# A change to a kernel

A Trainium2 kernel in Tile. Each change is traced through the code before it is run; then its result is given, and at the end why.

## The inputs

From the reference program:

~~~python
D_MODEL = 1024
BATCH = 1
SEQ = 512
DEPTH = 2
GRID_W = 64
CTX_LEN = 256
ROPE_BASE = 10000.0
EPS = 1e-6
N_MOD = 6
MLA_HEADS = 8
MLA_NOPE = 64
MLA_ROPE = 32
MLA_QK = MLA_NOPE + MLA_ROPE
MLA_V = 64
MLA_Q_RANK = 384
MLA_KV_RANK = 256
Q_BLOCK = 128
SWA_HEADS = 8
SWA_KV_HEADS = 2
SWA_GROUP = SWA_HEADS // SWA_KV_HEADS
SWA_DIM = 64
WINDOW = 128
WIN_BLOCK = 128
N_NEIGH = 2 * (WINDOW // WIN_BLOCK) + 1
D_MIX = MLA_HEADS * MLA_V + SWA_HEADS * SWA_DIM
Q_COLS = MLA_Q_RANK + SWA_HEADS * SWA_DIM
KV_COLS = MLA_KV_RANK + MLA_ROPE + 2 * SWA_KV_HEADS * SWA_DIM
D_IN = Q_COLS + KV_COLS
PEER_HEADS = 8
PEER_NKEYS = 128
PEER_EXPERTS = PEER_NKEYS * PEER_NKEYS
PEER_DQ = 256
PEER_DHALF = PEER_DQ // 2
PEER_TOPK = 16
PEER_CHUNK = 128
kernel_name = "hymba_mla_swa_peer_dit_block"
_drawn_inputs = setup_inputs
def setup_inputs(seed: int = 0) -> dict:
    key = jax.random.key(seed)
    ks = jax.random.split(key, 24)
    f32 = jnp.float32
    def nrm(k, shape, s):
        return s * jax.random.normal(k, shape, f32)
    L, D = DEPTH, D_MODEL
    return {
        "x": nrm(ks[0], (BATCH, SEQ, D), 1.0),
        "c": nrm(ks[1], (BATCH, D), 1.0),
        "ctx": nrm(ks[2], (BATCH, CTX_LEN, D), 1.0),
        "c_ctx": nrm(ks[3], (D,), 1.0),
        "ada_w": nrm(ks[4], (L, D, N_MOD * D), D ** -0.5),
        "ada_b": nrm(ks[5], (L, N_MOD * D), 0.01),
        "norm1_g": 1.0 + nrm(ks[6], (L, D), 0.02),
        "norm2_g": 1.0 + nrm(ks[7], (L, D), 0.02),
        "w_in": nrm(ks[8], (L, D, D_IN), D ** -0.5),
        "mla_qa_g": 1.0 + nrm(ks[9], (L, MLA_Q_RANK), 0.02),
        "mla_wuq": nrm(ks[10], (L, MLA_Q_RANK, MLA_HEADS * MLA_QK), MLA_Q_RANK ** -0.5),
        "mla_kva_g": 1.0 + nrm(ks[11], (L, MLA_KV_RANK), 0.02),
        "mla_wukv": nrm(ks[12], (L, MLA_KV_RANK, MLA_HEADS * (MLA_NOPE + MLA_V)), MLA_KV_RANK ** -0.5),
        "mla_qn_g": 1.0 + nrm(ks[13], (L, MLA_QK), 0.02),
        "mla_kn_g": 1.0 + nrm(ks[14], (L, MLA_QK), 0.02),
        "swa_qn_g": 1.0 + nrm(ks[15], (L, SWA_DIM), 0.02),
        "swa_kn_g": 1.0 + nrm(ks[16], (L, SWA_DIM), 0.02),
        "swa_sink": nrm(ks[17], (L, SWA_HEADS), 0.5),
        "w_out": nrm(ks[18], (L, D_MIX, D), D_MIX ** -0.5),
        "peer_wq": nrm(ks[19], (L, D, PEER_HEADS * PEER_DQ), D ** -0.5),
        "peer_keys": nrm(ks[20], (L, PEER_HEADS, 2, PEER_NKEYS, PEER_DHALF), PEER_DHALF ** -0.5),
        "peer_u": nrm(ks[21], (L, PEER_EXPERTS, D), D ** -0.5),
        "peer_v": nrm(ks[22], (L, PEER_EXPERTS, D), PEER_HEADS ** -0.5),
    }
def setup_inputs(seed=0):
    import zlib
    import numpy as np
    out = dict(_drawn_inputs(seed))
    spreads = {}
    factors = {'norm1_g': 5.046,
     'mla_qa_g': 7.436,
     'mla_kva_g': 4.186,
     'mla_qn_g': 8.0,
     'mla_kn_g': 8.0,
     'swa_qn_g': 6.959,
     'swa_kn_g': 6.882,
     'swa_sink': 8.0}
    for name, (base, spread) in spreads.items():
        noise = np.random.default_rng([zlib.crc32(name.encode()), seed]).standard_normal(out[name].shape)
        drawn = base * np.exp(spread * noise) if base else spread * noise
        out[name] = __import__('jax').numpy.asarray(drawn.astype(out[name].dtype))
    for name, factor in factors.items():
        out[name] = (out[name] * factor).astype(out[name].dtype)
    return out
~~~

## The kernel

This version passes the check below. Parts that the changes do not touch are left out, as marked.

~~~python
import math
from contextlib import ExitStack
import numpy as np
import concourse.bass as bass
import concourse.tile as tile
from concourse import mybir
from concourse._compat import with_exitstack
import concourse._compat as _compat
def _warn_once_fixed(msg, *args, **kwargs):
    kwargs.pop("level", None)
_compat.warn_once_per_call_stack = _warn_once_fixed
_compat.log.warn_once_per_call_stack = _warn_once_fixed
try:
    bass.log.warn_once_per_call_stack = _warn_once_fixed
except Exception:
    pass
F32 = mybir.dt.float32
F32R = mybir.dt.float32r
BF = mybir.dt.bfloat16
I32 = mybir.dt.int32
U32 = mybir.dt.uint32
AF = mybir.ActivationFunctionType
OP = mybir.AluOpType
AX = mybir.AxisListType
D = 1024
S = 512
C = 256
L = 2
P = 128
KC = D // P
H = 8
NOPE, ROPE, QK, VD = 64, 32, 96, 64
QR, KVR = 384, 256
SD = 64
NK = 128
TK = 16
NE = NK * NK
EPS = 1e-6
BIG = 1e30
PEXP = 3
DENSE = ((0, 1, 2), (1, 2))
QB = 2
GT = 8
AR = 1
GC = 16
V16 = 2
O2B = 4
ONACT = 2
ET = mybir.EngineType
MANUAL = {ET.PE, ET.DVE, ET.Activation, ET.Pool, ET.SP}
SHARE = ((0, 1), (0, 0, 1))
LAG = 4
LATE = (8, 16)
SPILL = (40, 0)
AHEAD = (0.46, 0.48)
PARTS = ((0, 0), (0, 1), (1, 0))
COLS = {"qa": (0, 384), "sq": (384, 512), "kva": (896, 288), "sk": (1184, 256)}
PAIRS = [(a, b) for a in range(TK) for b in range(TK) if (a + 1) * (b + 1) <= TK]
NP_ = len(PAIRS)
ROW0 = [float(sum(TK // (b + 1) for b in range(a))) for a in range(TK)]
BLOCKS = []
_o = 0
for _a in range(TK):
    _w = TK // (_a + 1)
    if BLOCKS and BLOCKS[-1][3] == _w:
        BLOCKS[-1][2] += 1
    else:
        BLOCKS.append([_o, _a, 1, _w])
    _o += _w
@with_exitstack
def body(ctx: ExitStack, tc: tile.TileContext, I, out):
    nc = tc.nc
    cst = ctx.enter_context(tc.tile_pool(name="cst", bufs=1))
    wts = ctx.enter_context(tc.tile_pool(name="wts", bufs=4))
    gat = ctx.enter_context(tc.tile_pool(name="gat", bufs=5))
    exp = ctx.enter_context(tc.tile_pool(name="exp", bufs=1))
    psv = ctx.enter_context(tc.tile_pool(name="psv", bufs=1, space=bass.MemoryType.PSUM))
    att = tmp = rou = sm = psb = psm = None
    def mm():
        return psm.tile([P, 512], F32, tag="m0", name="m0")
    def m1():
        return psm.tile([P, 512], F32, tag="m1", name="m1", bufs=2)
    q_ps = m1
    sc_ps = mm
    def big():
        return psb.tile([P, 1024], F32, tag="big", name="big")
    def acc_ps():
        return psv.tile([P, 512], F32, tag="acc", name="acc")
    def gv_tile(n):
        return gat.tile([P, n], F32, tag="gv", name="gv", bufs=5)
    def tm(tag, shape, dt=F32, bufs=1):
        return tmp.tile(list(shape), dt, tag=tag, name=tag, bufs=bufs)
    def ex(tag, shape, dt=F32, bufs=1):
        return exp.tile(list(shape), dt, tag=tag, name=tag, bufs=bufs)
    io = cst.tile([P, P], F32, name="io")
    nc.gpsimd.iota(io, pattern=[[1, P]], base=0, channel_multiplier=0, allow_small_or_imprecise_dtypes=True)
    pi = cst.tile([P, 1], F32, name="pi")
    nc.gpsimd.iota(pi, pattern=[[1, 1]], base=0, channel_multiplier=1, allow_small_or_imprecise_dtypes=True)
    ident = cst.tile([P, P], F32, name="ident")
    nc.vector.tensor_scalar(ident, io, pi, None, op0=OP.is_equal)
    identb = cst.tile([P, P], BF, name="identb")
    nc.vector.tensor_copy(identb, ident)
    mlo = cst.tile([P, P], BF, name="mlo")
    nc.vector.tensor_scalar(mlo, io, pi, -BIG, op0=OP.is_lt, op1=OP.mult)
    mhi = cst.tile([P, P], BF, name="mhi")
    nc.vector.tensor_scalar(mhi, io, pi, -BIG, op0=OP.is_gt, op1=OP.mult)
    eps_t = cst.tile([P, 1], F32, name="eps_t")
    nc.vector.memset(eps_t, EPS)
    NT = {"lat": S // P, "ctx": C // P}
    hcur = {}
    for st, src in (("ctx", I["ctx"]), ("lat", I["x"])):
        for i in range(NT[st]):
            hcur[st, i] = src[i * P:(i + 1) * P, :]
    def h_store(st, i, t, dst=None, q=nc.sync):
        if dst is None:
            dst = tc.dram_tile([P, D], F32, name=f"h_{st}{i}")
        q.dma_start(dst, t)
        hcur[st, i] = dst
    def h_load(st, i, tag="hld", bufs=2, q=nc.sync):
        t = tm(tag, (P, D), bufs=bufs)
        q.dma_start(t, hcur[st, i])
        return t
    cT = cst.tile([P, KC, 2], F32, name="cT")
    nc.sync.dma_start(cT, I["cT"])
    sT = cst.tile([P, KC, 2], F32, name="sT")
    nc.scalar.activation(sT, cT, AF.Silu)
    J = {"lat": 0, "ctx": 1}
    def big_w(src, cn):
        ws = []
        for c in range(src.shape[0] // (2 * P)):
            w = wts.tile([P, 2, 512], F32, tag="w4", name="w4")
            nc.sync.dma_start(w[:, :, :cn], src[c * 2 * P:(c + 1) * 2 * P].rearrange("(k p) n -> p k n", p=P))
            ws += [w[:, j, :] for j in range(2)]
        return ws
    gates = {(l, i): tc.dram_tile([2, D], F32, name=f"gate{l}{i}") for l in range(L) for i in (2, 5)}
    def ada_w(l, r, k):
        ws = []
        for i in range(2):
            w = wts.tile([P, 2, 512], F32, tag="w4", name="adaw")
            nc.sync.dma_start(w.rearrange("p j n -> p (j n)"),
                              I["ada_w"][l][k * P:(k + 1) * P, (2 * r + i) * D:(2 * r + i + 1) * D])
            ws += [w[:, j, :] for j in range(2)]
        return ws
    def ada_w_early(after):
        def load(l, r, k):
            ws = []
            for i in range(2):
                w = gv_tile(2 * 512).rearrange("p (j n) -> p j n", j=2)
                if after is not None and (r, k, i) == (0, 0, 0):
                    nc.vector.tensor_copy(w[:, 0, 0:1], after)
                nc.gpsimd.dma_start(w.rearrange("p j n -> p (j n)"),
                                    I["ada_w"][l][k * P:(k + 1) * P, (2 * r + i) * D:(2 * r + i + 1) * D])
                ws += [w[:, j, :] for j in range(2)]
            return ws
        return load
    def ada(l, m, early=None):
        for r in range(3):
# ... lines 158 to 176 left out
            for i in (2 * r, 2 * r + 1):
                t = cst.tile([P, KC, 2], F32, tag=f"mod{i}", name=f"mod{i}", bufs=2)
                j = 2 * (i % 2)
                nc.vector.tensor_copy(t.rearrange("p (j c) v -> p j c v", j=2), pv[:, j:j + 2, :, 0:2])
                if i in (1, 4):
                    g = cst.tile([P, KC], F32, tag=f"ng{i}", name=f"ng{i}")
# ... lines 183 to 186 left out
            yield
    def gate_row(t, l, i, st, n, q=nc.gpsimd):
        q.dma_start(t, gates[l, i][J[st]:J[st] + 1, n * 512:n * 512 + t.shape[1]].to_broadcast(list(t.shape)))
        return t
    def rstd_of(ss, n):
        nc.scalar.activation(ss, ss, AF.Sqrt, bias=eps_t, scale=1.0 / n)
        nc.vector.reciprocal(ss, ss)
        return ss
    def rms_rows(src, n, junk=None):
        if junk is None:
            junk = tm("upd", (P, D), BF)
        ss = sm.tile([P, 1], F32, tag="ss", name="ss")
        nc.scalar.activation(junk[:, :n], src, AF.Square, accum_out=ss)
        return rstd_of(ss, n)
    def diag(r):
        d = sm.tile([P, P], F32, tag="diag", name="diag", bufs=2)
        nc.vector.tensor_scalar(d, ident, r, None, op0=OP.mult)
        return d
    def modulated_T(dst, x, gm, sh, j):
        dg = diag(rms_rows(x, D))
        for half in range(2):
# ... lines 208 to 221 left out
    for t, w in (("m", ROPE), ("s", SD)):
        for f in ("cos_", "sin_"):
            trig[f + t] = cst.tile([P, S // P, w], F32, name=f + t)
            nc.sync.dma_start(trig[f + t], I[f + t])
    def layer_consts(l):
        k = {}
        n = 2 * QK + 2 * SD + H
        g = cst.tile([P, n], F32, tag="gains", name="gains")
# ... lines 230 to 234 left out
        cols = cst.tile([P, 9], F32, tag="gcols", name="gcols")
# ... lines 236 to 238 left out
        lat = cst.tile([P, 2], F32, tag="glat", name="glat")
# ... lines 240 to 244 left out
        ct, st = trig["cos_" + t][:, i], trig["sin_" + t][:, i]
# ... lines 246 to 253 left out
        gv = st.rearrange("p (x y q) -> p x y q", y=2, q=q)
# ... lines 255 to 260 left out
    def heads_ss(src, nh, w):
        sq = tm("pexp", (P, H * QK), bufs=PEXP)
        sqv = sq[:, :nh * w].rearrange("p (h w) -> p h w", w=w)
        nc.scalar.activation(sqv, src, AF.Square)
        ss = sm.tile([P, nh], F32, tag=f"hss{nh}", name="hss")
        nc.vector.reduce_sum(ss, sqv, axis=AX.X)
        return ss
    def low(ps, n):
        x = tm("lowr", (P, QR), bufs=2)
        dg = diag(rms_rows(ps[:, :n], n, x))
        nc.scalar.activation(x[:, :n], ps[:, :n], AF.Copy)
        return x, dg
    def low_rank(x, dg, n, gains, w2, bn):
# ... lines 274 to 285 left out
        return pb
    def heads_T(q, dst, cols, gain):
        for b in range(2):
            pt = m1()
            for h in range(4):
                nc.tensor.transpose(pt[:QK, h * P:(h + 1) * P], q[:, b * 4 + h, :], ident)
            nc.scalar.activation(dst[:, b * 4:(b + 1) * 4, cols], pt[:QK, :].rearrange("p (h t) -> p h t", t=P),
                                 AF.Copy, scale=gain[:QK])
    def fm_tile(name):
        return att.tile([P, KC, P], F32, tag="aT", name=name, bufs=3)
    def proj(aT, w, cn):
        ps = mm()
        for k in range(KC):
            nc.tensor.matmul(ps[:, :cn], aT[:, k, :], w[k][:, :cn],
                             start=(k == 0), stop=(k == KC - 1))
        return ps
    def in_w(l, grp):
        c0, cn = COLS[grp]
        return big_w(I["w_in"][l][:, c0:c0 + cn], cn), cn
    def project_kv(l, st, tiles, aT, K, kv):
# ... lines 306 to 308 left out
        for j in range(len(tiles)):
            ps = proj(aT[j], w, cn)
            krs = sm.tile([P, 1, ROPE], F32, tag="krs", name="krs", bufs=2)
# ... lines 312 to 314 left out
        for j, i in enumerate(tiles):
# ... lines 316 to 320 left out
            s1 = sm.tile([P, 1], F32, tag="ss", name="ss")
            j2 = sm.tile([P, ROPE], F32, tag="j2", name="j2", bufs=2)
# ... lines 323 to 353 left out
    def project_q(l, st, tiles, aT, K, qs):
        qT = [att.tile([QK, H, P], F32, tag="qT", name="qT", bufs=2) for _ in tiles]
        sqT = [att.tile([P, H // 2, P], F32, tag="sqT", name="sqT", bufs=2) for _ in tiles]
# ... lines 357 to 359 left out
        for c in range(QR // P):
            t = wts.tile([P, H * QK], F32, tag="w4", name="wuq")
# ... lines 362 to 397 left out
    def soft(ps, n, scale, sink):
        m = sm.tile([P, 1], F32, tag="mx", name="mx")
        nc.vector.reduce_max(m, ps[:, :n], axis=AX.X)
        nb = sm.tile([P, 1], F32, tag="nb", name="nb")
# ... lines 402 to 407 left out
        su = sm.tile([P, 1], F32, tag="su", name="su")
        nc.scalar.activation(e[:, :n], ps[:, :n], AF.Exp, bias=nb, scale=scale, accum_out=su)
        if sink is not None:
            es = sm.tile([P, 1], F32, tag="es", name="es")
# ... lines 412 to 414 left out
        d = sm.tile([P, P], F32, tag="dsu", name="dsu", bufs=3)
        nc.scalar.activation(d, ident, AF.Copy, scale=su)
        return e, d
    def pair_pv(pe, n, vof, dst):
        nb = n // P
        po = mm()[:, :P]
        for b0 in range(0, nb, 2):
            bn = min(2, nb - b0)
            pt = m1()
            for b in range(bn):
                for x in range(2):
                    nc.tensor.matmul(pt[:, (2 * b + x) * P:(2 * b + x + 1) * P],
                                     pe[x][0][:, (b0 + b) * P:(b0 + b + 1) * P], pe[x][1], start=True, stop=True)
            eT = tm("peT", (P, 4, P), bufs=3)
            dv = eT[:, :2 * bn, :].rearrange("p b t -> p (b t)")
            nc.scalar.activation(dv, pt[:, :2 * bn * P], AF.Copy)
            for b in range(bn):
                for x in range(2):
                    nc.tensor.matmul(po[x * VD:(x + 1) * VD, :], vof(x, b0 + b), eT[:, 2 * b + x, :],
                                     start=(b0 + b == 0), stop=(b0 + b == nb - 1))
        nc.scalar.activation(dst, po, AF.Copy)
    def attend(l, st, i, qT, sqT, K, kv):
        nk = C if st == "ctx" else C + S
        oT = fm_tile("oT")
        for c in range(H // 2):
            yield
            pe = []
            for h in (2 * c, 2 * c + 1):
                ps = big()
                for k0 in range(0, nk, 512):
                    n = min(512, nk - k0)
                    nc.tensor.matmul(ps[:, k0:k0 + n], qT[:, h, :], kv["kT"][:, h, k0:k0 + n],
                                     start=True, stop=True)
                pe.append(soft(ps, nk, QK ** -0.5, None))
            pair_pv(pe, nk, lambda x, kt: kv["v"][:, kt, (2 * c + x) * VD:(2 * c + x + 1) * VD],
                    oT[:, c, :])
        j0, j1 = (0, 0) if st == "ctx" else (max(0, i - 1), min(NT[st], i + 2))
        nk2 = C + (j1 - j0) * P
        for c in range(H // 2):
# ... lines 454 to 456 left out
            for x in range(2):
                hp = x * SD
                q = sqT[hp:hp + SD, c, :]
                ps = big()
                nc.tensor.matmul(ps[:, :C], q, kv["skT"][hp:hp + SD, g, :C], start=True, stop=True)
                for j in range(j0, j1):
                    dst = ps[:, C + (j - j0) * P:C + (j - j0 + 1) * P]
                    nc.tensor.matmul(dst, q, kv["skT"][hp:hp + SD, g, C + j * P:C + (j + 1) * P],
                                     start=True, stop=(j == i))
                    if j != i:
                        nc.tensor.matmul(dst, identb, mlo if j < i else mhi, start=False, stop=True)
                pe.append(soft(ps, nk2, SD ** -0.5, K["sink"][:, 2 * c + x:2 * c + x + 1]))
            pair_pv(pe, nk2, lambda x, kt: kv["sv"][:, kt if kt < 2 else kt + j0, g * SD:(g + 1) * SD],
                    oT[:, 4 + c, :])
        return oT
    def out_proj(l, tiles, oT, m):
        pb = [big() for _ in tiles]
        for n in range(2):
            w = big_w(I["w_out"][l][:, n * 512:(n + 1) * 512], 512)
            for p, o in zip(pb, oT):
                for k in range(KC):
                    nc.tensor.matmul(p[:, n * 512:(n + 1) * 512], o[:, k, :], w[k], start=(k == 0), stop=(k == KC - 1))
            yield
        res = []
        for p, (st, i) in zip(pb, tiles):
            h = h_load(st, i)
            for n in range(2):
                cs = slice(n * 512, (n + 1) * 512)
                gb = gate_row(rou.tile([P, 512], F32, tag="gate", name="gate"), l, 2, st, n, nc.sync)
                u = tm("upd", (P, 512))
                nc.vector.tensor_tensor(u, p[:, cs], gb, OP.mult)
                nc.vector.tensor_tensor(h[:, cs], h[:, cs], u, OP.add)
            h_store(st, i, h)
            bT = fm_tile("bT")
            modulated_T(bT, h, m[4], m[3], J[st])
            yield
            if st == "lat" and i in DENSE[l]:
                bd = tc.dram_tile([P, KC, P], F32, name=f"bT_{i}")
                nc.sync.dma_start(bd, bT)
            else:
                bt = tm("hld", (P, D), bufs=2)
                for half in range(2):
                    ps = m1()
                    for c in range(4):
                        nc.tensor.transpose(ps[:, c * P:(c + 1) * P], bT[:, half * 4 + c, :], ident)
                    nc.scalar.activation(bt[:, half * 512:(half + 1) * 512], ps, AF.Copy)
                bd = tc.dram_tile([P, D], F32, name=f"b_{st}{i}")
                nc.sync.dma_start(bd, bt)
            res.append((bT, bd))
        return res
    def route(l, bTs):
        res = [(exp.tile([P, 16, TK], F32, tag="v16", name="v16", bufs=V16),
                exp.tile([P, 16, TK], U32, tag="i16", name="i16", bufs=V16)) for _ in bTs]
        n = len(bTs)
        z = 4 // n
        def best(hp, keys, q):
            ps = sc_ps()
            for x in range(z):
                for t in range(n):
                    c = slice((x * n + t) * P, (x * n + t + 1) * P)
                    nc.tensor.matmul(ps[:, c], q[:, c], keys[:, (hp + x) % 4, :], start=True, stop=True)
            for x in range(z):
                for t, (v16, i16) in enumerate(res):
                    s = ps[:, (x * n + t) * P:(x * n + t + 1) * P]
                    v, ix = v16[:, hp + x], i16[:, hp + x]
                    r = rou.tile([P, NK], F32, tag="mrep", name="mrep", bufs=1)
                    nc.vector.max(v[:, 0:8], s)
                    nc.vector.max_index(ix[:, 0:8], v[:, 0:8], s)
                    nc.vector.match_replace(r, v[:, 0:8], s, -3e38)
                    nc.vector.max(v[:, 8:16], r)
                    nc.vector.max_index(ix[:, 8:16], v[:, 8:16], r)
        pend = None
        for hp in range(0, 16, z):
            if hp % 4 == 0:
                keys = rou.tile([P, 4, NK], F32, tag="keys", name="keys", bufs=2)
                nc.sync.dma_start(keys, I["keysT"][l][:, hp:hp + 4, :])
            ps = q_ps()
            for x in range(z):
                yield
                w = wts.tile([P, KC, P], F32, tag="w4", name="wq")
                nc.sync.dma_start(w, I["wq"][l][hp + x])
                for t, bT in enumerate(bTs):
                    for k in range(KC):
                        c = slice((x * n + t) * P, (x * n + t + 1) * P)
                        nc.tensor.matmul(ps[:, c], w[:, k, :], bT[:, k, :], start=(k == 0), stop=(k == KC - 1))
            if pend:
                best(*pend)
            q = rou.tile([P, 512], F32, tag="pq", name="pq", bufs=1)
            nc.scalar.activation(q, ps, AF.Copy)
            pend = (hp, keys, q)
        best(*pend)
        return res
    def fold16(x):
        for n in (1, 2, 4, 8):
            y = x.rearrange("p (a z) k -> p a z k", z=2 * n)
            nc.vector.tensor_tensor(y[:, :, 0], y[:, :, 0], y[:, :, n], OP.add)
        return x[:, 0]
    def choose(v16, i16, dn):
        vv = v16.rearrange("p (h s) k -> p h s k", s=2)
        cand = exp.tile([P, H, NP_], F32, tag="cand", name="cand")
        for o, a, na, w in BLOCKS:
            for x in range(na if w > 1 else 1):
                if w > 1:
                    d_ = cand[:, :, o + x * w:o + (x + 1) * w]
                    x0 = vv[:, :, 0, a + x:a + x + 1].to_broadcast([P, H, w])
                    x1 = vv[:, :, 1, 0:w]
                else:
                    d_ = cand[:, :, o:o + na]
                    x0 = vv[:, :, 0, a:a + na]
                    x1 = vv[:, :, 1, 0:1].to_broadcast([P, H, na])
                nc.vector.tensor_tensor(d_, x0, x1, OP.add)
        cv = exp.tile([P, H, TK], F32, tag="cv", name="cv")
        ci = exp.tile([P, H, TK], U32, tag="ci", name="ci")
        for h in range(H):
            if h % 4 == 0:
                yield
            c = cand[:, h, :]
            nc.vector.max(cv[:, h, 0:8], c)
            nc.vector.max_index(ci[:, h, 0:8], cv[:, h, 0:8], c)
            nc.vector.match_replace(c, cv[:, h, 0:8], c, -3e38)
            nc.vector.max(cv[:, h, 8:16], c)
            nc.vector.max_index(ci[:, h, 8:16], cv[:, h, 8:16], c)
        cb = exp.tile([P, TK, H], BF, tag="cb", name="cb")
        nc.vector.tensor_copy(cb, ci.rearrange("p h k -> p k h"))
        cb = cb.rearrange("p k h -> p (k h)")
        sb = exp.tile([P, 2, TK, H], BF, tag="sb", name="sb")
        nc.vector.tensor_copy(sb, i16.rearrange("p (h s) k -> p s k h", s=2))
        sd = exp.tile([P, 2, TK, H], BF, tag="sd", name="sd")
        nc.vector.tensor_copy(sd[:, :, 0], sb[:, :, 0])
        nc.vector.tensor_tensor(sd[:, :, 1:], sb[:, :, 1:], sb[:, :, :TK - 1], OP.subtract)
        m = exp.tile([P, TK, P], BF, tag="m16", name="m16")
        m4 = m.rearrange("p a (k h) -> p a k h", h=H)
        ij = exp.tile([P, 2, P], BF, tag="ij", name="ij")
        def look(x, steps, s_):
            for a in range(TK):
                nc.vector.tensor_scalar(m[:, a], x, steps[a], None, op0=OP.is_ge)
            nc.vector.tensor_tensor(m4, m4, sd[:, s_].unsqueeze(2).to_broadcast([P, TK, TK, H]), OP.mult)
            nc.vector.tensor_copy(ij[:, s_], fold16(m))
# ... lines 595 to 603 left out
        ef = exp.tile([P, P], F32, tag="ef" + dn, name="ef", bufs=2)
        nc.vector.scalar_tensor_tensor(ef, ij[:, 0], float(NK), ij[:, 1], op0=OP.mult, op1=OP.add)
        g = exp.tile([P, TK, H], F32, tag="g" + dn, name="g", bufs=2)
        ce = exp.tile([P, H, TK], F32, tag="ce", name="ce")
        nc.vector.tensor_tensor(ce, cv, cv[:, :, 0:1].to_broadcast([P, H, TK]), OP.subtract)
        nc.scalar.activation(ce, ce, AF.Exp)
        gs = exp.tile([P, H], F32, tag="gs", name="gs")
# ... lines 611 to 615 left out
    def behind(ins, gather):
        if free[0]:
            tc.add_manual_dep(ins.ins, gather.ins.name,
                              mybir.DependencyInfo(mybir.DependencyClass.NoSync, mybir.DependencyReason.DATA), reason="lag")
    def u_rows(l, ef, g, bd):
        bt = gat.tile([P, D], F32, tag="btok", name="btok", bufs=1)
        nc.gpsimd.dma_start(bt, bd)
        idx = exp.tile([P, P], I32, tag="idx", name="idx", bufs=2)
        nc.vector.tensor_copy(idx, ef)
        a = exp.tile([P, P], F32, tag="a", name="a", bufs=2)
        got = []
        def dot(k, t):
            return nc.vector.tensor_tensor_reduce(out=t, in0=t, in1=bt, scale=1.0, scalar=0.0,
                                                  op0=OP.mult, op1=OP.add, accum_out=a[:, k:k + 1])
        for k in range(P):
            t = gat.tile([P, D], F32, tag="gv", name="u", bufs=5)
            ins = nc.gpsimd.indirect_dma_start(out=t, out_offset=None, in_=I[f"u{l}"],
                                               in_offset=bass.IndirectOffsetOnAxis(ap=idx[:, k:k + 1], axis=0))
            got.append((k, t))
            if len(got) > LAG:
                behind(dot(*got.pop(0)), ins)
            yield
        for x in got:
            dot(*x)
        nc.scalar.activation(a, a, AF.Gelu)
        nc.vector.tensor_tensor(a, a, g, OP.mult)
        return a
    def v_rows(l, st, i, ef, w, dst):
        if dst is None:
            dst = tc.dram_tile([P, D], F32, name=f"h_{st}{i}")
        idx = exp.tile([P, P], I32, tag="idx", name="idx", bufs=2)
        nc.vector.tensor_copy(idx, ef)
        accs = [gat.tile([P, D], F32, tag=f"vacc{x}", name="vacc", bufs=1) for x in range(2)]
        got, begun = [], set()
        def add(k, t):
            turns = SHARE[0 if free[0] else 1]
            x = turns[k % len(turns)]
            if k == P - 1 and len(begun) == 1:
                x = 1 - min(begun)
            acc = accs[x]
            if x not in begun:
                begun.add(x)
                return nc.scalar.activation(acc, t, AF.Copy, scale=w[:, k:k + 1])
            elif x:
                ins = nc.scalar.activation(t, t, AF.Copy, scale=w[:, k:k + 1])
                nc.gpsimd.tensor_tensor(acc, acc, t, OP.add)
                return ins
            else:
                return nc.vector.scalar_tensor_tensor(acc, t, w[:, k:k + 1], acc, op0=OP.mult, op1=OP.add)
        for k in range(P):
            t = gv_tile(D)
            ins = nc.gpsimd.indirect_dma_start(out=t, out_offset=None, in_=I[f"v{l}"],
                                               in_offset=bass.IndirectOffsetOnAxis(ap=idx[:, k:k + 1], axis=0))
            got.append((k, t))
            if len(got) > LAG:
                behind(add(*got.pop(0)), ins)
            yield
        for x in got:
            add(*x)
        gb = gate_row(gv_tile(D), l, 5, st, 0)
        acc = accs[0]
        nc.vector.tensor_tensor(acc, acc, accs[1], OP.add)
        nc.vector.tensor_tensor(acc, acc, gb, OP.mult)
        h = gv_tile(D)
        nc.gpsimd.dma_start(h, hcur[st, i])
        nc.vector.tensor_tensor(h, h, acc, OP.add)
        nc.gpsimd.dma_start(dst, h)
        hcur[st, i] = dst
    def both(a, b):
        val = None
        live = [a, b]
        while live:
            for x in list(live):
                try:
                    next(x)
                    yield
                except StopIteration as e:
                    live.remove(x)
                    if x is a:
                        val = e.value
        return val
    def experts(jobs, together):
        prev = iter(())
        for n, (l, st, i, (ef, g), bd, dst) in enumerate(jobs):
            if n not in together:
                yield from prev
                prev = iter(())
            w = yield from both(u_rows(l, ef, g, bd), prev)
            prev = v_rows(l, st, i, ef, w, dst)
        yield from prev
    def one_hots(jobs, n, Gd):
        _, ef, g, _, _ = jobs[n]
        ps = acc_ps()
        nc.tensor.transpose(ps[:, :P], ef, ident)
        nc.tensor.transpose(ps[:, P:2 * P], g, ident)
        ix = rou.tile([P, P], I32, tag="ix", name="ix")
        nc.vector.tensor_copy(ix, ps[:, :P])
        gT = rou.tile([P, P], F32, tag="gT", name="gT")
        nc.vector.tensor_copy(gT, ps[:, P:2 * P])
        ii = []
        for op, v in ((OP.logical_shift_right, 7), (OP.bitwise_and, NK - 1)):
            x = rou.tile([P, P], I32, tag="mrep", name="iy", bufs=1)
            nc.vector.tensor_scalar(x, ix, v, None, op0=op)
            y = rou.tile([P, P], F32, tag=f"i{v}", name="i12")
            nc.vector.tensor_copy(y, x)
            ii.append(y)
        i1, i2 = ii
        nT = rou.tile([P, P], F32, tag="nT", name="nT")
        nc.vector.tensor_scalar(nT, gT, -1.0, None, op0=OP.mult)
        for b in range(P // GT):
            ar = rou.tile([P, NK, GT], F32, tag="ar", name="ar", bufs=AR)
            for q in range(0, GT, 4):
                t0 = b * GT + q
                o1 = rou.tile([P, 4, NK], F32, tag="o1", name="o1", bufs=2)
                nc.vector.tensor_tensor(o1, io.unsqueeze(1).to_broadcast([P, 4, NK]),
                                        i1[:, t0:t0 + 4].unsqueeze(2).to_broadcast([P, 4, NK]), OP.is_equal)
                ps = acc_ps()
                for x in range(4):
                    o2 = rou.tile([P, NK], F32, tag="o2", name="o2", bufs=O2B)
                    c = slice(t0 + x, t0 + x + 1)
                    if x < ONACT:
                        nc.scalar.activation(o2, io, AF.Abs, bias=i2[:, c], scale=-1.0)
                        nc.scalar.activation(o2, o2, AF.Relu, bias=gT[:, c], scale=nT[:, c])
                    else:
                        nc.vector.tensor_scalar(o2, io, i2[:, c], gT[:, c], op0=OP.is_equal, op1=OP.mult)
                    nc.tensor.matmul(ps[:, x * NK:(x + 1) * NK], o1[:, x], o2, start=True, stop=True)
                nc.scalar.activation(ar[:, :, q:q + 4].rearrange("p i t -> p t i"),
                                     ps.rearrange("p (t i) -> p t i", i=NK), AF.Copy)
                yield
            nc.sync.dma_start(Gd[:, n * (P // GT) + b], ar)
    def dense_experts(l, jobs, Gd, m, den, psd):
        n = len(jobs)
        T = n * P
        NB = T // GT
        gate = gate_row(den.tile([P, D], F32, name="gate"), l, 5, "lat", 0)
        def split(hi, lo, x):
            nc.scalar.activation(hi, x, AF.Copy)
            nc.vector.tensor_tensor(lo, x, hi.bitcast(F32), OP.subtract)
        def fetch(src):
            x = wts.tile([P, D], F32, tag="w4", name="raw")
            nc.sync.dma_start(x, src)
            return x
        def parts(x, tag):
            y = den.tile([P, 2, D], F32R, tag=tag, name=tag, bufs=2)
            split(y[:, 0], y[:, 1], x)
            return y
        b = den.tile([P, 2, KC, T], F32R, name="b")
        for k in range(0, KC, 2):
            x = wts.tile([P, 2, T], F32, tag="w4", name="raw")
            for t, (_, _, _, bd, _) in enumerate(jobs):
                nc.sync.dma_start(x[:, :, t * P:(t + 1) * P], bd[:, k:k + 2, :])
            split(b[:, 0, k:k + 2], b[:, 1, k:k + 2], x)
        acc = [[psd.tile([P, 512], F32, tag=f"o{2 * t + x}", name="o") for x in range(2)] for t in range(n)]
        def down(e, W, v):
            for t in range(n):
                c = slice(t * P, (t + 1) * P)
                for a_, b_ in PARTS:
                    for x in range(2):
                        nc.tensor.matmul(acc[t][x], W[:, a_, c], v[:, b_, x * 512:(x + 1) * 512],
                                         start=(e == 0 and (a_, b_) == PARTS[0]), stop=(e == NK - 1 and (a_, b_) == PARTS[-1]))
        vt = I[f"v{l}"].rearrange("(a b) d -> b a d", b=NK)
        gc = None
        ru = {e: fetch(I[f"uT{l}"][e]) for e in range(1)}
        us, vs, Ws = {0: parts(ru.pop(0), "u")}, {}, {}
        ru[1] = fetch(I[f"uT{l}"][1])
        rv = {0: fetch(vt[0])}
        yield
        for e in range(NK):
            if e % GC == 0:
                gc = []
                for x in range(0, NB, NB // 2):
                    gc.append(den.tile([P, NB // 2, GC, GT], F32, tag="G", name="G", bufs=3))
# ... lines 788 to 796 left out
            A = psd.tile([P, T], F32, tag="A", name="A")
# ... lines 798 to 801 left out
            w = den.tile([P, T], F32, tag="w", name="w", bufs=2)
# ... lines 803 to 806 left out
            W = den.tile([P, 2, T], F32R, tag="W", name="W", bufs=2)
# ... lines 808 to 812 left out
        for t, (i, _, _, _, dst) in enumerate(jobs):
            if dst is None:
                dst = tc.dram_tile([P, D], F32, name=f"h_lat{i}")
            h = wts.tile([P, D], F32, tag="w4", name="h")
            nc.sync.dma_start(h, hcur["lat", i])
            for x in range(2):
                cs = slice(x * 512, (x + 1) * 512)
                y = wts.tile([P, 512], F32, tag="w4", name="y")
                nc.vector.tensor_tensor(y, acc[t][x], gate[:, cs], OP.mult)
                nc.vector.tensor_tensor(h[:, cs], h[:, cs], y, OP.add)
            nc.sync.dma_start(dst, h)
            hcur["lat", i] = dst
    def norms(l, st, tiles, m, keep):
        aT = []
        for i in tiles:
            t = fm_tile("aT")
            aT.append(t)
            if (l, st, i) in kept:
                nc.sync.dma_start(t, kept.pop((l, st, i)))
                continue
            modulated_T(t, h_load(st, i), m[1], m[0], J[st])
            if keep:
                kept[l, st, i] = tc.dram_tile([P, KC, P], F32, name=f"aT_{st}{i}")
                nc.sync.dma_start(kept[l, st, i], t)
        return aT
    kept = {}
    def go(l, st, i, m, got, js, ds):
        (v16, i16), bd = got.pop((st, i))
        dense = st == "lat" and i in DENSE[l]
        ef, g = yield from choose(v16, i16, "d" if dense else "")
        dst = out[i * P:(i + 1) * P, :] if l == L - 1 else None
        if dense:
            ds.append((i, ef, g, bd, dst))
        else:
            js.append((l, st, i, (ef, g), bd, dst))
    def run(*gens):
        for g in gens:
            for _ in g:
                pass
    def par(*gens):
        live = [[0, n, g] for g, n in gens]
        while live:
            x = min(live, key=lambda x: x[0] / x[1])
            x[0] += 1
            if next(x[2], x) is x:
                live.remove(x)
    mods = [[] for _ in range(L)]
    for l in range(L):
        m = mods[l]
        js, ds, got = [], [], {}
        Gd = tc.dram_tile([P, len(DENSE[l]) * P // GT, NK, GT], F32, name="Gd")
        with ExitStack() as es:
            pool = lambda nm, bufs, **k: es.enter_context(tc.tile_pool(name=f"{nm}{l}", bufs=bufs, **k))
            att, tmp, rou, sm = pool("att", 1), pool("tmp", 2), pool("rou", 1), pool("sm", 2)
            psb = pool("psb", 2, space=bass.MemoryType.PSUM)
            psm = pool("psm", 1, space=bass.MemoryType.PSUM)
            K = layer_consts(l)
            kv = {"kT": att.tile([QK, H, C + S], F32, tag="kT", name="kT"),
                  "v": att.tile([P, (C + S) // P, H * VD], F32, tag="v", name="v"),
                  "skT": att.tile([P, 2, C + S], F32, tag="skT", name="skT"),
                  "sv": att.tile([P, (C + S) // P, 2 * SD], F32, tag="sv", name="sv")}
            qs, os, bs = {}, {}, {}
            def KV(st, *tiles):
                aT = norms(l, st, tiles, m, st == "lat")
                yield
                yield from project_kv(l, st, tiles, aT, K, kv)
            def Q(st, *tiles):
                aT = norms(l, st, tiles, m, False)
                yield
                yield from project_q(l, st, tiles, aT, K, qs)
            def KVQ(st, *tiles):
                aT = norms(l, st, tiles, m, False)
                yield
                yield from project_kv(l, st, tiles, aT, K, kv)
                yield from project_q(l, st, tiles, aT, K, qs)
            def A(st, i):
                os[st, i] = yield from attend(l, st, i, *qs.pop((st, i)), K, kv)
            def O(*tiles):
                res = yield from out_proj(l, tiles, [os.pop(x) for x in tiles], m)
                bs.update(zip(tiles, res))
            def R(*tiles):
                b = [bs.pop(x) for x in tiles]
                res = yield from route(l, [x[0] for x in b])
                for x, r, y in zip(tiles, res, b):
                    got[x] = r, y[1]
            def G(st, i):
                yield from go(l, st, i, m, got, js, ds)
            def GH(i):
                yield from go(l, "lat", i, m, got, js, ds)
                yield from one_hots(ds, len(ds) - 1, Gd)
            c, t = "ctx", "lat"
            if l == 0:
                a = ada(l, m)
                next(a)
                run(KVQ(c, 0, 1))
                run(a, A(c, 0), O((c, 0)))
                early = qs[c, 1][1][:, 0, 0:1]
                par((A(c, 1), 16), (R((c, 0)), 16))
                run(G(c, 0), ada(1, mods[1], early))
                run(KV(t, 0, 1), KV(t, 2, 3), Q(t, 0, 1), A(t, 0), O((c, 1), (t, 0)))
                par((A(t, 1), 8), (R((c, 1), (t, 0)), 16))
                run(G(c, 1), O((t, 1)), Q(t, 2, 3))
                par((A(t, 2), 8), (R((t, 1)), 16), (GH(0), 40))
                run(O((t, 2)))
                par((A(t, 3), 8), (R((t, 2)), 16), (GH(1), 40))
                run(O((t, 3)))
                par((R((t, 3)), 16), (GH(2), 40))
                run(G(t, 3))
            else:
                run(KV(c, 0, 1), KV(t, 0, 1), left, KV(t, 2, 3), Q(t, 0), A(t, 0), O((t, 0)))
                run(R((t, 0)), Q(t, 1), A(t, 1))
                run(G(t, 0), O((t, 1)), Q(t, 2, 3))
                par((A(t, 2), 8), (R((t, 1)), 16))
                run(O((t, 2)))
                par((A(t, 3), 8), (R((t, 2)), 16), (GH(1), 40))
                run(O((t, 3)))
                par((R((t, 3)), 16), (GH(2), 40))
                run(G(t, 3))
        with ExitStack() as es:
            den = es.enter_context(tc.tile_pool(name=f"den{l}", bufs=1))
            psd = es.enter_context(tc.tile_pool(name=f"psd{l}", bufs=1, space=bass.MemoryType.PSUM))
            rows = experts(js, ())
            n = 256 * len(js)
            dense = dense_experts(l, ds, Gd, m, den, psd)
            next(dense)
            for _ in range(int(n * AHEAD[l])):
                next(rows)
            es.enter_context(tc.manual_schedule(engines=MANUAL))
            free[0] = False
            rest = n - int(n * AHEAD[l]) - SPILL[l]
            for e, _ in enumerate(dense):
                for _ in range(rest * max(0, e + 1 - LATE[l]) // (NK - LATE[l]) - rest * max(0, e - LATE[l]) // (NK - LATE[l])):
                    next(rows, None)
            if not SPILL[l]:
                run(rows)
            left = rows
            free[0] = True
def _rope_tables(rot):
    q = rot // 4
    f = np.float32
    inv = (f(10000.0) ** (-np.arange(q, dtype=f) / f(q))).astype(f)
    rows = np.repeat(np.arange(S // 64, dtype=f), 64)
    cols = np.tile(np.arange(64, dtype=f), S // 64)
    ar, ac = rows[:, None] * inv, cols[:, None] * inv
    ang = np.concatenate([ar, ar, ac, ac], -1)
    sgn = np.concatenate([-np.ones(q), np.ones(q), -np.ones(q), np.ones(q)]).astype(f)
    lay = lambda t: np.ascontiguousarray(t.astype(f).reshape(S // P, P, rot).transpose(1, 0, 2))
    return lay(np.cos(ang)), lay(np.sin(ang) * sgn)
def kernel(**inputs):
    import concourse.bacc as bacc
    from concourse.bass_utils import run_bass_kernel_spmd
    n = {k: np.asarray(v) for k, v in inputs.items()}
    fm = lambda a, k: a.reshape(L, k, P).transpose(0, 2, 1)
    A = {}
    A["x"] = n["x"].reshape(S, D)
    A["ctx"] = n["ctx"].reshape(C, D)
    A["cT"] = np.stack([n["c"].reshape(D), n["c_ctx"]], -1).reshape(KC, P, 2).transpose(1, 0, 2)
    A["ada_w"] = n["ada_w"]
    A["ada_b"] = np.zeros((L, 3, 4, 32, 512), np.float32)
    A["ada_b"][:, :, :, :2] = n["ada_b"].reshape(L, 3, 4, 1, 512)
    A["ada_b"] = A["ada_b"].reshape(L, 3, P, 512)
    A["n1"], A["n2"] = fm(n["norm1_g"], KC), fm(n["norm2_g"], KC)
    A["w_in"] = n["w_in"]
    A["wuq"] = n["mla_wuq"]
    A["wukv"] = n["mla_wukv"].reshape(L, KVR, H, 2, 64).transpose(0, 1, 3, 2, 4).reshape(L, KVR, 1024)
    A["w_out"] = n["w_out"]
    A["wq"] = n["peer_wq"].reshape(L, KC, P, 16, P).transpose(0, 3, 2, 1, 4)
    A["keysT"] = n["peer_keys"].reshape(L, 16, NK, P).transpose(0, 3, 1, 2)
    A["gains"] = np.concatenate([n["mla_qn_g"], n["mla_kn_g"], n["swa_qn_g"], n["swa_kn_g"], n["swa_sink"]], -1)
    pad = np.zeros((L, P - QK), np.float32)
# ... lines 983 to 986 left out
    for l in range(L):
        A[f"u{l}"], A[f"v{l}"] = n["peer_u"][l], n["peer_v"][l]
        A[f"uT{l}"] = n["peer_u"][l].reshape(NK, NK, KC, P).transpose(1, 3, 2, 0).reshape(NK, P, D)
    for nm, w in (("m", ROPE), ("s", SD)):
        A["cos_" + nm], A["sin_" + nm] = _rope_tables(w)
    A = {k: np.ascontiguousarray(v) for k, v in A.items()}
    nc = bacc.Bacc("TRN2", target_bir_lowering=False, num_devices=1)
    I = {k: nc.dram_tensor(k, v.shape, mybir.dt.from_np(v.dtype), kind="ExternalInput").ap() for k, v in A.items()}
    out = nc.dram_tensor("out_0_dram", (S, D), F32, kind="ExternalOutput").ap()
    with tile.TileContext(nc, schedule_with_timeline_sim=True) as tc:
        body(tc, I, out)
    r = run_bass_kernel_spmd(nc, [A], core_ids=[0])
    return r.results[0]["out_0_dram"].reshape(1, S, D)
~~~

## The check

Each version is built for the chip and then run in the instruction-level simulator with its race detector on. The run must end, and the outputs must be finite and agree with the reference within bounds. A version can fail by a data race, a semaphore race, a deadlock, NaN or inf, wrong values, a read of memory that it has not written, or a refusal by the build. The simulator fills memory that was never written with NaN and refuses most reads of bytes that still belong to an earlier tile. Tile gives a tile its slot at its first write; tiles of one tag take their slots in the order in which the code first writes them, while other ready work may be reordered; a deadlock over slots is found when the kernel is built.

## Change 1, to the kernel above

~~~diff
--- before.py
+++ after.py
@@ -44,6 +44,8 @@
 AR = 1
 GC = 16
 V16 = 2
+STEPS = (1, 2)
+RG = 50
 O2B = 4
 ONACT = 2
 ET = mybir.EngineType
@@ -469,6 +471,8 @@
             pair_pv(pe, nk2, lambda x, kt: kv["sv"][:, kt if kt < 2 else kt + j0, g * SD:(g + 1) * SD],
                     oT[:, 4 + c, :])
         return oT
+    AFTER = ("lat", 3)
+    held = {}
     def out_proj(l, tiles, oT, m):
         pb = [big() for _ in tiles]
         for n in range(2):
@@ -502,15 +506,18 @@
                     nc.scalar.activation(bt[:, half * 512:(half + 1) * 512], ps, AF.Copy)
                 bd = tc.dram_tile([P, D], F32, name=f"b_{st}{i}")
                 nc.sync.dma_start(bd, bt)
+                if (st, i) == AFTER:
+                    held[l] = tc.dram_tile([P, KC, P], F32, name="bT_held")
+                    nc.sync.dma_start(held[l], bT)
             res.append((bT, bd))
         return res
-    def route(l, bTs):
+    def route(l, bTs, late=False):
         res = [(exp.tile([P, 16, TK], F32, tag="v16", name="v16", bufs=V16),
                 exp.tile([P, 16, TK], U32, tag="i16", name="i16", bufs=V16)) for _ in bTs]
         n = len(bTs)
         z = 4 // n
         def best(hp, keys, q):
-            ps = sc_ps()
+            ps = acc_ps() if late else sc_ps()
             for x in range(z):
                 for t in range(n):
                     c = slice((x * n + t) * P, (x * n + t + 1) * P)
@@ -525,16 +532,25 @@
                     nc.vector.match_replace(r, v[:, 0:8], s, -3e38)
                     nc.vector.max(v[:, 8:16], r)
                     nc.vector.max_index(ix[:, 8:16], v[:, 8:16], r)
+        def load(hp):
+            if hp % 4 == 0:
+                ks[hp] = rou.tile([P, 4, NK], F32, tag="keys", name="keys", bufs=2)
+                nc.sync.dma_start(ks[hp], I["keysT"][l][:, hp:hp + 4, :])
+            ws[hp] = wts.tile([P, KC, P], F32, tag="w4", name="wq")
+            nc.sync.dma_start(ws[hp], I["wq"][l][hp])
+        ks, ws = {}, {}
+        if late:
+            load(0)
         pend = None
         for hp in range(0, 16, z):
-            if hp % 4 == 0:
-                keys = rou.tile([P, 4, NK], F32, tag="keys", name="keys", bufs=2)
-                nc.sync.dma_start(keys, I["keysT"][l][:, hp:hp + 4, :])
-            ps = q_ps()
+            ps = acc_ps() if late else q_ps()
             for x in range(z):
                 yield
-                w = wts.tile([P, KC, P], F32, tag="w4", name="wq")
-                nc.sync.dma_start(w, I["wq"][l][hp + x])
+                if not late:
+                    load(hp + x)
+                elif hp + x + 1 < 16:
+                    load(hp + x + 1)
+                w = ws.pop(hp + x)
                 for t, bT in enumerate(bTs):
                     for k in range(KC):
                         c = slice((x * n + t) * P, (x * n + t + 1) * P)
@@ -543,8 +559,14 @@
                 best(*pend)
             q = rou.tile([P, 512], F32, tag="pq", name="pq", bufs=1)
             nc.scalar.activation(q, ps, AF.Copy)
-            pend = (hp, keys, q)
-        best(*pend)
+            pend = (hp, ks[hp // 4 * 4], q)
+            if late:
+                yield
+                best(*pend)
+                pend = None
+                yield
+        if pend:
+            best(*pend)
         return res
     def fold16(x):
         for n in (1, 2, 4, 8):
@@ -681,28 +703,13 @@
         nc.vector.tensor_tensor(h, h, acc, OP.add)
         nc.gpsimd.dma_start(dst, h)
         hcur[st, i] = dst
-    def both(a, b):
-        val = None
-        live = [a, b]
-        while live:
-            for x in list(live):
-                try:
-                    next(x)
-                    yield
-                except StopIteration as e:
-                    live.remove(x)
-                    if x is a:
-                        val = e.value
-        return val
-    def experts(jobs, together):
-        prev = iter(())
-        for n, (l, st, i, (ef, g), bd, dst) in enumerate(jobs):
-            if n not in together:
-                yield from prev
-                prev = iter(())
-            w = yield from both(u_rows(l, ef, g, bd), prev)
-            prev = v_rows(l, st, i, ef, w, dst)
-        yield from prev
+    def experts(jobs):
+        n = 0
+        while n < len(jobs):
+            l, st, i, (ef, g), bd, dst = jobs[n]
+            w = yield from u_rows(l, ef, g, bd)
+            yield from v_rows(l, st, i, ef, w, dst)
+            n += 1
     def one_hots(jobs, n, Gd):
         _, ef, g, _, _ = jobs[n]
         ps = acc_ps()
@@ -856,6 +863,16 @@
             x[0] += 1
             if next(x[2], x) is x:
                 live.remove(x)
+    def choice(l, m, got, js, ds):
+        st, i = AFTER
+        bT = rou.tile([P, KC, P], F32, tag="bT", name="bT")
+        nc.sync.dma_start(bT, held[l])
+        r, = yield from route(l, [bT], True)
+        got[AFTER] = r, bs.pop(AFTER)[1]
+        yield from go(l, st, i, m, got, js, ds)
+    def then(*gens):
+        for g in gens:
+            yield from g
     mods = [[] for _ in range(L)]
     for l in range(L):
         m = mods[l]
@@ -914,35 +931,40 @@
                 run(G(c, 1), O((t, 1)), Q(t, 2, 3))
                 par((A(t, 2), 8), (R((t, 1)), 16), (GH(0), 40))
                 run(O((t, 2)))
-                par((A(t, 3), 8), (R((t, 2)), 16), (GH(1), 40))
+                par((A(t, 3), 8), (then(R((t, 2)), GH(2)), RG), (GH(1), 40))
                 run(O((t, 3)))
-                par((R((t, 3)), 16), (GH(2), 40))
-                run(G(t, 3))
             else:
                 run(KV(c, 0, 1), KV(t, 0, 1), left, KV(t, 2, 3), Q(t, 0), A(t, 0), O((t, 0)))
                 run(R((t, 0)), Q(t, 1), A(t, 1))
                 run(G(t, 0), O((t, 1)), Q(t, 2, 3))
                 par((A(t, 2), 8), (R((t, 1)), 16))
                 run(O((t, 2)))
-                par((A(t, 3), 8), (R((t, 2)), 16), (GH(1), 40))
+                par((A(t, 3), 8), (then(R((t, 2)), GH(2)), RG), (GH(1), 40))
                 run(O((t, 3)))
-                par((R((t, 3)), 16), (GH(2), 40))
-                run(G(t, 3))
         with ExitStack() as es:
             den = es.enter_context(tc.tile_pool(name=f"den{l}", bufs=1))
             psd = es.enter_context(tc.tile_pool(name=f"psd{l}", bufs=1, space=bass.MemoryType.PSUM))
-            rows = experts(js, ())
-            n = 256 * len(js)
+            rou = es.enter_context(tc.tile_pool(name=f"late{l}", bufs=1))
+            rows = experts(js)
+            n = 256 * (len(js) + 1)
             dense = dense_experts(l, ds, Gd, m, den, psd)
             next(dense)
             for _ in range(int(n * AHEAD[l])):
                 next(rows)
             es.enter_context(tc.manual_schedule(engines=MANUAL))
             free[0] = False
-            rest = n - int(n * AHEAD[l]) - SPILL[l]
+            late = choice(l, m, got, js, ds)
+            done, rest = int(n * AHEAD[l]), n - int(n * AHEAD[l]) - SPILL[l]
+            first = done
             for e, _ in enumerate(dense):
-                for _ in range(rest * max(0, e + 1 - LATE[l]) // (NK - LATE[l]) - rest * max(0, e - LATE[l]) // (NK - LATE[l])):
-                    next(rows, None)
+                for _ in range(STEPS[l]):
+                    next(late, None)
+                while done < first + rest * max(0, e + 1 - LATE[l]) // (NK - LATE[l]):
+                    if done >= 256 * len(js):
+                        next(late)
+                    else:
+                        next(rows)
+                        done += 1
             if not SPILL[l]:
                 run(rows)
             left = rows
@@ -993,7 +1015,7 @@
     nc = bacc.Bacc("TRN2", target_bir_lowering=False, num_devices=1)
     I = {k: nc.dram_tensor(k, v.shape, mybir.dt.from_np(v.dtype), kind="ExternalInput").ap() for k, v in A.items()}
     out = nc.dram_tensor("out_0_dram", (S, D), F32, kind="ExternalOutput").ap()
-    with tile.TileContext(nc, schedule_with_timeline_sim=True) as tc:
+    with tile.TileContext(nc) as tc:
         body(tc, I, out)
     r = run_bass_kernel_spmd(nc, [A], core_ids=[0])
     return r.results[0]["out_0_dram"].reshape(1, S, D)
~~~

### Trace

1. The diff, in order.
- Constants `STEPS`, `RG`; `AFTER`, `held` inside `body`.
- `out_proj`: for ("lat", 3), a DRAM copy `held[l]` of `bT` on the SP queue.
- `route`: new `late` flag. Late, both PSUM tiles come from `acc_ps()` (pool `psv`, tag `acc`, `bufs=1`). Loads move into `load(hp)` (tags `keys` x2, `w4` x4), one step ahead when late, with `best` run at once.
- `experts`: `both` goes; jobs run serially and the list is re-read.
- `choice` and `then` are new.
- In both layers, `GH(2)` moves into `par((A(t, 3), 8), (then(R((t, 2)), GH(2)), RG), (GH(1), 40))`. R and G of lat 3 leave this phase.
- Dense phase: a new `rou` pool `late{l}`, the `late` generator, new step counting.
- `TileContext` loses `schedule_with_timeline_sim=True`.

2. `held[l]`. Can `bT` be read back before it is written? `nc.sync.dma_start(held[l], bT)` is traced in `out_proj` inside `run(O((t, 3)))`, and `choice` loads it in the dense phase. Both sit on one DRAM tile whose dependency Tile tracks with semaphores. `bs` receives ("lat", 3) from `O`, and `bs.pop(AFTER)[1]` is the row-major `bd`. Lat 3 is in neither `DENSE[0]` nor `DENSE[1]`, so that branch is the one taken. The bytes are written first.

3. `route`, not late, n = 1: z = 4, hp = 0, 4, 8, 12. `load(0)` allocates `ks[0]` because 0 % 4 == 0; loads 1 to 3 add only weights; `pend` takes `ks[hp // 4 * 4]`. For n = 2: z = 2, and hp = 2 gives `ks[0]`, already loaded. Last trip: n = 1, hp = 12 uses `ks[12]`. The key indices equal the old ones.

4. `route`, late: `load(0)` first, then `load(hp + x + 1)` up to 15. At hp = 0, x = 3, `load(4)` takes the second `keys` slot; `load(8)` at hp = 4, x = 3 needs the slot of `ks[0]`, whose last reader is `best(0)`, traced before. The query sums in `acc` are copied to `q` before `best` takes its own `acc` tile. Layer 0's dense phase has 6 `o` banks plus `A`, so 7, and `psv` adds one: 8 of 8. The `w4` slots carry at most two `wq` tiles beside the raw fetches; the dense loop's own fetches lie in left-out lines, so this is not settled further.

5. Late pool: bT 4096, keys 2 x 2048, mrep 512, pq 2048, about 10.5 KiB per partition. `den` in layer 0 prints gate 4, u and v 32 (if v is also made by `parts`), b 24, G 36, w 3, W 6 KiB, about 105. With `wts` 16, `gat` 32, `exp` about 19 and `cst` under 10, the sum is near 193 KiB, against roughly 208 usable by the Trainium skill's SBUF page. It fits.

6. Step counting: layer 0 has two jobs before lat 3 (ctx 0 and ctx 1), so n = 768, and `done` starts at int(768 x 0.46) = 353, below 512. Rows for lat 3 begin only once `js` holds it: while `done >= 256 * len(js)`, the loop advances `late` instead. `experts` tests `len(jobs)` when it resumes after job 2, but the 512th `next` ends on job 2's last yield, before that test. The counting holds.

7. The `par` with two `GH` generators. Can `one_hots` of lat 1 and of lat 2 be open together, and does any tag forbid it? Let Y be the yields of `choose`; the printed ones are 2, at h = 0 and h = 4, and left-out lines may add some. `one_hots` yields 16 x 2 = 32 times, so GH(1) ends near share (Y + 32)/40. `route` yields 16 times, so GH(2) enters `one_hots` near share (16 + Y)/50. With Y = 2 that is 0.36 against 0.85. No nonnegative Y makes (16 + Y)/50 reach (Y + 32)/40. At 0.36 GH(1) has taken about 14 steps: 2 in `choose`, about 12 of its 32 groups traced. So about 20 groups of GH(1) are traced after GH(2)'s opening lines. The overlap is real in layer 0 and again in layer 1.

8. Slots in that overlap. GH(2) opens with `ps = acc_ps()`, two transposes into it, then `nc.vector.tensor_copy(ix, ps[:, :P])` and `nc.vector.tensor_copy(gT, ps[:, P:2 * P])`. `rou` is `pool("rou", 1)`, so `gT`, `i7`, `i127` and `nT` have one slot each.
- GH(1)'s `gT` is read in every remaining group: `bias=gT[:, c]` in the Relu, `gT[:, c]` in the DVE form.
- So GH(2)'s `gT` copy waits until GH(1)'s last group has read its own `gT`.
- Until that copy, GH(2)'s `acc` tile keeps its reader pending, so the only `acc` slot stays taken.

9. Can GH(1) run ahead to free `gT`? Each of its remaining groups calls `ps = acc_ps()` and matmuls into it. Tag `acc` has `bufs=1`, and its tiles are first written in code order, so GH(1)'s next group comes after GH(2)'s transposes. Its o2 writes could advance a little, but `o2` has 4 slots, each released by a matmul into that missing `acc` tile. With about 20 groups left, about 80 `o2` tiles are needed; four slots cannot carry GH(1) to its end.

10. The cycle: GH(2)'s `gT` copy waits for GH(1)'s last `gT` reader; that reader waits for `o2` slots; those wait for GH(1)'s matmuls; they wait for `acc`; `acc` waits for GH(2)'s `gT` copy. Does reordering escape it? This phase is not manually scheduled, but first writes within tag `acc` keep code order, and every edge here is a slot or data edge, not a priority. In the kernel before the change each `par` had a single `GH`, so one `one_hots` ended before the next began. Nothing printed closes this one.

11. The removed `schedule_with_timeline_sim=True` changes priorities only and cannot supply a second `gT` or `acc` slot. `choice` runs in the dense phase, with no other `acc` user in the printed lines.

12. Weighing: values, indices, space and the late path show no fault in the printed lines. The slot cycle in layer 0's `par` is certain for any Y and lies earliest, so the build should stop on a deadlock over slots before anything is simulated.

Verdict before the run: it deadlocks (chance of passing: 6 in 100).

### Result

The version deadlocked.

~~~text
DeadlockException: Deadlock detected!
Tile gT_7855 (needed by I-7856, InstTensorCopy from kernel.py::721) is waiting for a slot of tag 'gT' (without tag= or offset=, a tile's tag is its name) of pool 'rou0' (bufs=1); all of that tag's slots are held by gT_7135.
Tile iy_7861 (needed by I-7862, InstTensorScalarPtr from kernel.py::725) is waiting for a slot of tag 'mrep' of pool 'rou0' (bufs=1); all of that tag's slots are held by iy_7857.
Tile i12_7859 (needed by I-7860, InstTensorCopy from kernel.py::727) is waiting for a slot of tag 'i7' of pool 'rou0' (bufs=1); all of that tag's slots are held by i12_7139.
Tile u_11747 (needed by I-11750, InstDMACopy from kernel.py::654) is waiting for a slot of tag 'gv' of pool 'gat' (bufs=5); all of that tag's slots are held by u_11141, u_11146, u_11151, u_11156, u_11742.
If the tiles on a line above must be live at the same time, raise bufs= for their tag or give some of them another tag.
  line 1018, in kernel: with tile.TileContext(nc) as tc:
~~~

## Trying a fix

Steps 7 to 10 found it: gT_7855, iy_7861 and i12_7859 are GH(2)'s opening tiles, while gT_7135 and i12_7139 belong to the unfinished GH(1). The u_11747 line likely follows: its dots stand behind stalled dense work. One_hots calls must run singly; more buffers would need AR=2 too.

~~~diff
--- before.py
+++ after.py
@@ -915,7 +915,12 @@
             def G(st, i):
                 yield from go(l, st, i, m, got, js, ds)
+            busy = []
             def GH(i):
                 yield from go(l, "lat", i, m, got, js, ds)
+                while busy:
+                    yield
+                busy.append(i)
                 yield from one_hots(ds, len(ds) - 1, Gd)
+                busy.pop()
             c, t = "ctx", "lat"
             if l == 0:
~~~

GH(2) yields until GH(1) has traced its last group, so gT, i7, ar and acc never serve two one_hots calls at once. No slot or byte is added, par keeps advancing GH(1), and ds keeps its order. The late route was never reached: its w4 tiles share four slots with dense fetches under manual order, and left-out yields in choose affect the counts. That hidden part is the main risk. Chance of passing: 75 in 100.

The patched version passed the check.

The pass confirms that running `one_hots` singly removes the deadlock, and that the late route builds and runs; the patched version was not run on a chip. The patch cures the fault and gives up only the overlap of two `one_hots` bodies. More slots, `ar` included, would be another place, untested. The `u_11747` reading guesses at left-out lines. "never reached" says too much: the error comes when `TileContext` closes, after the late route was traced, and the message does not show how far its ordering had come.

## Why change 1 failed

The rule is the check's: a tile takes its slot at its first write, tiles of one tag take theirs in code order, and a slot returns only after its tile's last use. Two bodies that share single-slot tags therefore need the earlier one to finish without any slot that the later one cannot give back before the earlier one ends. Before the change these lines were safe because no `par` held more than one `GH`, so one `one_hots` was traced to its end before the next opened. The message does not print the `acc` leg of the cycle; it comes from the code, and the passing run agrees with it.

On a chip. The build stops while the instructions are being ordered, so no program exists and nothing reaches a chip.

The trace in hindsight. Steps 7 to 10 decided it, with the real cause. Step 7's "about 14 steps" and "about 12" are rough: with Y = 2, the opening is step 19 of the `then` generator, taken at 18/50 = 0.36, when GH(1) has taken 15 steps, 13 of them groups; 19 remain. Step 9's "about 80" is then 76. Neither alters the finding. Step 10's "each `par` had a single `GH`" is false: of eight `par` calls in the kernel before the change, five held one and three none. Step 11's "changes priorities only" is a guess. Y rests on left-out lines, but the inequality holds for every Y. The patched version keeps the late route, its pool and its step counting, and ran to the end, so the doubts over `w4` slots, space and counting did not come true.

To carry over. When a change interleaves two generators that use the same single-slot tags, compute from the scheduler's shares whether both are open together, then check whether the first can finish its reads without a slot that the second holds and cannot give back until the first has finished.
